# A change to a kernel

A Trainium2 kernel in raw Bass. Each change is traced through the code before it is run; then its result is given, and at the end why.

## The inputs

From the reference program:

~~~python
D_MODEL = 1024
BATCH = 1
SEQ = 512
DEPTH = 1
ATTN_HEADS = 8
ATTN_HEAD_DIM = 64
ATTN_WIDTH = ATTN_HEADS * ATTN_HEAD_DIM
HGRN_HEADS = 8
HGRN_HEAD_DIM = 64
HGRN_WIDTH = HGRN_HEADS * HGRN_HEAD_DIM
MIX_WIDTH = ATTN_WIDTH + HGRN_WIDTH
IN_SIZES = (ATTN_WIDTH, ATTN_WIDTH, ATTN_WIDTH, HGRN_WIDTH, HGRN_WIDTH, HGRN_WIDTH, HGRN_WIDTH)
IN_WIDTH = sum(IN_SIZES)
MOBA_BLOCK = 256
MOBA_TOPK = 3
Q_BLOCK = 64
HGRN_CHUNK = 64
N_BUCKETS = 32
MAX_DISTANCE = 128
N_GROUPS = 4
EXPERTS_PER_GROUP = 4
N_EXPERTS = N_GROUPS * EXPERTS_PER_GROUP
EXPERT_TOPK = 2
D_EXPERT = 512
LN_EPS = 1e-5
RMS_EPS = 1e-6
DEEPNORM_ALPHA = (2.0 * DEPTH) ** 0.25
DEEPNORM_BETA = (8.0 * DEPTH) ** -0.25
kernel_name = 'hybrid_moba_hgrn2_hiermoe_deepnorm'
_drawn_inputs = setup_inputs
def setup_inputs(seed: int = 0) -> dict:
    key = jax.random.key(seed)
    ks = jax.random.split(key, 20)
    f32 = jnp.float32
    nrm = lambda k, shape: jax.random.normal(k, shape, f32)
    beta = DEEPNORM_BETA
    col_scale = jnp.concatenate([jnp.full((s,), sc, f32) for s, sc in
                                 zip(IN_SIZES, (1.0, 1.0, beta, 1.0, 1.0, beta, 1.0))])
    return {
        'x': nrm(ks[0], (BATCH, SEQ, D_MODEL)),
        'w_in': nrm(ks[1], (DEPTH, D_MODEL, IN_WIDTH)) * D_MODEL ** -0.5 * col_scale,
        't5_bias': nrm(ks[2], (N_BUCKETS, ATTN_HEADS)) * 0.5,
        'hgrn_lb_logits': nrm(ks[3], (DEPTH + 1, HGRN_WIDTH)) * 0.5,
        'hgrn_norm_w': 1.0 + 0.01 * nrm(ks[4], (DEPTH, HGRN_WIDTH)),
        'w_o': nrm(ks[5], (DEPTH, MIX_WIDTH, D_MODEL)) * MIX_WIDTH ** -0.5 * beta,
        'ln1_g': 1.0 + 0.01 * nrm(ks[6], (DEPTH, D_MODEL)),
        'ln1_b': 0.01 * nrm(ks[7], (DEPTH, D_MODEL)),
        'w_group': nrm(ks[8], (DEPTH, D_MODEL, N_GROUPS)) * D_MODEL ** -0.5,
        'b_group': 0.01 * nrm(ks[9], (DEPTH, N_GROUPS)),
        'w_expert': nrm(ks[10], (DEPTH, N_GROUPS, D_MODEL, EXPERTS_PER_GROUP)) * D_MODEL ** -0.5,
        'b_expert': 0.01 * nrm(ks[11], (DEPTH, N_GROUPS, EXPERTS_PER_GROUP)),
        'w_gate': nrm(ks[12], (DEPTH, N_EXPERTS, D_MODEL, D_EXPERT)) * D_MODEL ** -0.5,
        'w_up': nrm(ks[13], (DEPTH, N_EXPERTS, D_MODEL, D_EXPERT)) * D_MODEL ** -0.5,
        'w_down': nrm(ks[14], (DEPTH, N_EXPERTS, D_EXPERT, D_MODEL)) * D_EXPERT ** -0.5 * beta,
        'ln2_g': 1.0 + 0.01 * nrm(ks[15], (DEPTH, D_MODEL)),
        'ln2_b': 0.01 * nrm(ks[16], (DEPTH, D_MODEL)),
    }
def setup_inputs(seed=0):
    import zlib
    import numpy as np
    out = dict(_drawn_inputs(seed))
    spreads = {}
    factors = {'t5_bias': 3.17,
     'hgrn_lb_logits': 2.69,
     'hgrn_norm_w': 8.0,
     'ln1_g': 4.435,
     'ln1_b': 4.144,
     'b_group': 8.0,
     'b_expert': 8.0,
     'ln2_g': 5.722,
     'ln2_b': 5.715}
    for name, (base, spread) in spreads.items():
        noise = np.random.default_rng([zlib.crc32(name.encode()), seed]).standard_normal(out[name].shape)
        drawn = base * np.exp(spread * noise) if base else spread * noise
        out[name] = jnp.asarray(drawn.astype(out[name].dtype))
    for name, factor in factors.items():
        out[name] = (out[name] * factor).astype(out[name].dtype)
    return out
~~~

## The kernel

This version passes the check below. Parts that the changes do not touch are left out, as marked.

~~~python
import math
from contextlib import ExitStack
import numpy as np
import concourse.bass as bass
from concourse import mybir
F32 = mybir.dt.float32
F32R = mybir.dt.float32r
BF16 = mybir.dt.bfloat16
I32 = mybir.dt.int32
U32 = mybir.dt.uint32
ALU = mybir.AluOpType
ACT = mybir.ActivationFunctionType
AX = mybir.AxisListType
P = 128
SEQ, D, WIDTH, HEADS, DH = 512, 1024, 512, 8, 64
T = SEQ // P
# ... lines 17 to 21 left out
NG, EPG, NE, DE = 4, 4, 16, 512
# ... lines 23 to 33 left out
EARLY = 4
UNIT = 2048
RING = 12
# ... lines 37 to 45 left out
C_ID, C_TRI, C_ONE = 0, P, 2 * P
# ... lines 47 to 79 left out
    half = N_BUCKETS // 2
# ... lines 81 to 87 left out
def build(nc, t, out):
    with ExitStack() as ctx:
        def sb(name, shape, dt=F32):
            return ctx.enter_context(nc.sbuf_tensor(name, shape, dt))
        def sem(name):
            return ctx.enter_context(nc.semaphore(name))
        def sems(name, n):
            return [sem(f"{name}{i}") for i in range(n)]
# ... lines 96 to 100 left out
        ring = sb("ring", [P, RING, UNIT])
# ... lines 102 to 116 left out
        ident = cst[:, C_ID:C_ID + P]
        tri = cst[:, C_TRI:C_TRI + P]
        ones = cst[:, C_ONE:C_ONE + P]
        def flat(slot):
            return ring[:, slot, :]
        x_tok = ring[:, 10:12, :].rearrange("p a (b d) -> p (a b) d", d=D)
        hq = flat(3).rearrange("p (a s) -> p a s", a=PAIRS)
        hk = flat(4).rearrange("p (a s) -> p a s", a=PAIRS)
        hb = flat(5).rearrange("p (a s) -> p a s", a=PAIRS)
        wlev = [flat(n).rearrange("p (a s) -> p a s", a=PAIRS) for n in LEVEL_SLOTS]
        qe = flat(8).rearrange("p (a s) -> p a s", a=PAIRS)
        logf = flat(9).rearrange("p (a s) -> p a s", a=PAIRS)
        ke_tok = flat(9).rearrange("p (i c) -> p i c", i=T)
        amat = flat(10).rearrange("p (g n) -> p g n", g=4)
        hv = flat(11).rearrange("p (i c) -> p i c", i=T)
        mix_r = flat(3).rearrange("p (i c) -> p i c", i=T)
# ... lines 133 to 135 left out
        aq = flat(5).rearrange("p (a s) -> p a s", a=PAIRS)
# ... lines 137 to 139 left out
        av = flat(7).rearrange("p (i c) -> p i c", i=T)
        strips = ring[:, 8:10, :].rearrange("p a (h n) -> p (a h) n", n=SEQ)
# ... lines 142 to 144 left out
        x_res = ring[:, 9:11, :].rearrange("p a (b d) -> p (a b) d", d=D)
        lng = flat(11)[:, 0:D]
        lnb = flat(11)[:, D:2 * D]
        x1_out = ring[:, 0:2, :].rearrange("p a (b d) -> p (a b) d", d=D)
# ... lines 149 to 162 left out
        f_x1 = ring[:, 3:5, :].rearrange("p a (b d) -> p (a b) d", d=D)
        f_g, f_b = flat(5)[:, 0:D], flat(5)[:, D:2 * D]
# ... lines 165 to 178 left out
        def p_buf(h, i):
            return flat(10 + h % 2)[:, o_off(i):o_off(i) + P * (i + 1)]
        def pt_buf(h, i):
            if h % 2 == 0:
                return flat(4)[:, o_off(i):o_off(i) + P * (i + 1)]
            if i < 3:
                return flat(10)[:, 1280 + o_off(i):1280 + o_off(i) + P * (i + 1)]
# ... lines 186 to 193 stand in the diff
        lbm = small[:, 8:12]
        lbe = small[:, 12:20].rearrange("p (r a) -> p r a", r=2)
        lbs = small[:, 20:24]
        lb = small[:, 24:28]
        oml = small[:, 28:32]
        noml = small[:, 32:36]
# ... lines 200 to 207 left out
        rstd = small[:, 288:292]
# ... lines 209 to 212 left out
        eps_fin = small[:, 320:321]
        w_now = small[:, 322:324]
        last_row = small[:, 324:325]
        zsum = small[:, 326:334]
        nmu = small[:, 334:338]
        ssq = small[:, 338:342]
        warm = small[:, 342:343]
# ... lines 220 to 232 left out
        s_ident, s_const, s_lb, s_small = sem("s_ident"), sem("s_const"), sem("s_lb"), sem("s_small")
        s_x, s_piece, s_zeros = sems("s_xin", 2), sems("s_piece", 4), sem("s_zeros")
        s_raw = sems("s_raw", RING)
        s_hi, s_lo, s_used = sem("s_hi"), sem("s_lo"), sem("s_used")
        s_hifirst, s_lofirst = sem("s_hifirst"), sem("s_lofirst")
        s_xt, s_xthi, s_xtlo = sem("s_xt"), sem("s_xthi"), sem("s_xtlo")
        s_bank, s_evac = sem("s_bank"), sem("s_evac")
        s_dve, s_pool = sem("s_dve"), sem("s_pool")
        s_lbready, s_lnf, s_kk, s_scan = sem("s_lbready"), sem("s_lnf"), sem("s_kk"), sem("s_scan")
        s_eb, s_d, s_ed, s_qe, s_ke = sem("s_eb"), sem("s_d"), sem("s_ed"), sem("s_qe"), sem("s_ke")
        s_w, s_qz, s_zero = sem("s_w"), sem("s_qz"), sem("s_zero")
        s_ket, s_ketok, s_kv, s_state = sem("s_ket"), sem("s_ketok"), sem("s_kv"), sem("s_state")
        s_prod, s_copied, s_qkhi, s_qklo, s_av = sem("s_prod"), sem("s_copied"), sem("s_qkhi"), sem("s_qklo"), sem("s_av")
        s_sq, s_ms, s_sqrt, s_gate = sem("s_sq"), sem("s_ms"), sem("s_sqrt"), sem("s_gate")
        s_tab, s_strip, s_stripsb, s_stripd, s_strips = sem("s_tab"), sem("s_strip"), sem("s_stripsb"), sem("s_stripd"), sem("s_strips")
        s_score, s_logit, s_prob, s_pt, s_ptsb, s_pv, s_mixa = sem("s_score"), sem("s_logit"), sem("s_prob"), sem("s_pt"), sem("s_ptsb"), sem("s_pv"), sem("s_mixa")
        s_mixt, s_mixthi, s_mixtlo = sem("s_mixt"), sem("s_mixthi"), sem("s_mixtlo")
        s_router, s_wsum, s_part, s_logt = sem("s_router"), sem("s_wsum"), sem("s_part"), sem("s_logt")
        s_wo, s_xres, s_lnw, s_var, s_std, s_x1 = sem("s_wo"), sem("s_xres"), sem("s_lnw"), sem("s_var"), sem("s_std"), sem("s_x1")
        s_x1out, s_x1t, s_x1tsb, s_logits, s_wr = sem("s_x1out"), sem("s_x1t"), sem("s_x1tsb"), sem("s_logits"), sem("s_wr")
        s_inter, s_rgated, s_mixr, s_flag = sem("s_inter"), sem("s_rgated"), sem("s_mixr"), sem("s_flag")
        s_cent, s_x1last, s_finlast, s_rexp, s_mask, s_pos, s_addr = sem("s_cent"), sem("s_x1last"), sem("s_finlast"), sem("s_rexp"), sem("s_mask"), sem("s_pos"), sem("s_addr")
        s_xtlofirst = sem("s_xtlofirst")
        s_onehot, s_placed, s_rec = sem("s_onehot"), sem("s_placed"), sem("s_rec")
        s_pads, s_slotw, s_slots = sem("s_pads"), sem("s_slotw"), sem("s_slots")
        s_out, s_x1n, s_rneed = sem("s_out"), sem("s_x1n"), sem("s_rneed")
        s_st1, s_st2, s_bn, s_res = sem("s_st1"), sem("s_st2"), sem("s_bn"), sem("s_res")
        s_slotd = sem("s_slotd")
        s_xg = sems("s_xg", 2)
        s_et, s_ethi, s_etlo = sem("s_et"), sem("s_ethi"), sem("s_etlo")
        s_silu, s_h, s_ht, s_hthi, s_htlo = sem("s_silu"), sem("s_h"), sem("s_ht"), sem("s_hthi"), sem("s_htlo")
        s_y = sem("s_y")
        s_yout = sems("s_yout", 2)
        s_ov = {n: sem(f"s_ov_{n}") for n in ("turn", "free", "idx", "w", "xg", "xt", "xtsb", "gu", "silu", "h", "ht", "htsb", "y", "ysb", "yout", "acc")}
        s_wnow, s_acc, s_ylast, s_ylo = sem("s_wnow"), sem("s_acc"), sem("s_ylast"), sem("s_ylo")
        s_comb, s_zsum, s_nmu, s_rstd = sem("s_comb"), sem("s_zsum"), sem("s_nmu"), sem("s_rstd")
        s_xo, s_lolast = sem("s_xo"), sem("s_lolast")
        w_in = t["w_in"].rearrange("(k p) (b n) -> p k b n", p=P, n=WIDTH)
        w_o = t["w_o"].rearrange("(k p) d -> p k d", p=P)
        wg = t["w_gate"].rearrange("e (p k) f -> e p (k f)", p=P)
        wu = t["w_up"].rearrange("e (p k) f -> e p (k f)", p=P)
        wd = t["w_down"].rearrange("e (p c) d -> e p (c d)", p=P)
        def bank(b, n=512):
            return psum[:, b, 0:n]
        def banks(b, n):
            return psum[:, b:b + n, :].rearrange("p b n -> p (b n)")
# ... lines 279 to 284 left out
        def _(sp):
            def mixer_unit(u):
                if u >= MIX_RING:
                    sp.wait_ge(s_lo, u - MIX_RING + 1)
                dst = ring[:, u % MIX_RING, :]
# ... lines 290 to 296 left out
            sp.dma_start(x_tok[:, :, 0:D // 2], x_in[:, :, 0:D // 2]).then_inc(s_x[0], 16)
            sp.dma_start(ident, t["c_main"][:, C_ID:C_ID + P]).then_inc(s_ident, 16)
            for k in range(4):
                sp.dma_start(ring[:, 0, k * WIDTH:(k + 1) * WIDTH], w_in[:, k, BLOCKS[0], :]).then_inc(s_piece[k], 16)
            sp.dma_start(x_tok[:, :, D // 2:D], x_in[:, :, D // 2:D]).then_inc(s_x[1], 16)
# ... lines 302 to 332 left out
            def expert_unit(m, e_g, e_d, slot):
                kind, half = m
                src, e = {"g": (wg, e_g), "u": (wu, e_g), "d": (wd, e_d)}[kind]
                sp.dma_start(ring[:, slot, :], src[bass.ds(e, 1), :, half * UNIT:(half + 1) * UNIT].rearrange("a p n -> (a p) n")).then_inc(s_raw[slot], 16)
            sp.wait_ge(s_pv, NU)
            sp.dma_start(x_res, t["x"].rearrange("(i p) d -> p i d", p=P)).then_inc(s_xres, 16)
            sp.dma_start(lng, t["ln1_g"].broadcast_to((P, D))).then_inc(s_lnw, 16)
            sp.dma_start(lnb, t["ln1_b"].broadcast_to((P, D))).then_inc(s_lnw, 16)
# ... lines 341 to 349 left out
            for i in range(2):
                sp.wait_ge(s_x1, i + 1)
# ... lines 352 to 357 left out
            sp.wait_ge(s_x1, T - 1)
# ... lines 359 to 364 left out
            sp.wait_ge(s_cent, T)
# ... lines 366 to 385 left out
                kind = step[(n - 4) % 6]
                if s == NE:
                    kind = [("d", 0), ("d", 1)][n - (4 + 6 * (NE - 1))]
                sp.wait_ge(s_lo, n + 7)
                expert_unit(kind, s, s - 1, (n + 3) % RING)
            sp.wait_ge(s_lo, MIX_UNITS + 6 * NE - RING + 4)
# ... lines 392 to 397 stand in the diff
            load_sums(s_xo)
            sp.wait_ge(s_flag, 2)
            over = sp.value_load(over_i[0:1, 0:1], min_val=0, max_val=1)
            with sp.If(over > 0):
                sp.wait_ge(s_lo, MIX_UNITS + 6 * NE)
                sp.wait_ge(s_slotw, 16 * 2 * T)
                ov_slots = slot_dram.rearrange("(r p e) c -> r e p c", p=P, e=NE)
                with sp.Fori(0, ROUNDS) as r:
                    with sp.Fori(0, NE) as e:
                        sp.wait_ge(s_ov["free"], r * NE + e + 1)
                        sp.dma_start(ov_rec[:, :], ov_slots[bass.ds(r + 1, 1), bass.ds(e, 1), :, :].rearrange("a b p c -> (a b p) c")).then_inc(s_ov["idx"], 16)
                        for q in range(6):
                            sp.dma_start(ring[:, OV_SLOTS[q], :], (wg, wu, wd)[q // 2][bass.ds(e, 1), :, (q % 2) * UNIT:(q % 2 + 1) * UNIT].rearrange("a p n -> (a p) n")).then_inc(s_ov["w"], 16)
# ... lines 411 to 423 stand in the diff
            pool.wait_ge(s_small, 16 * 3)
            pool.wait_ge(s_scan, PAIRS)
            b_ch = hb.rearrange("p a (c s) -> p (a c) s", s=CH)
            pool.tensor_tensor(wlev[1].rearrange("p a (c s) -> p (a c) s", s=CH), b_ch,
                               b_ch[:, :, CH - 1:CH].broadcast_to((P, PAIRS * NCH, CH)), ALU.subtract).then_inc(s_d, 1)
            for l, m in enumerate(LEVELS):
                if l == 1:
# ... lines 431 to 449 left out
            def gather(e):
                index = first[:, e, 0:1] if e < EARLY else slots[:, e, 0:1]
                if e >= 2:
                    pool.wait_ge(s_et, e - 1)
                pool.indirect_dma_start(out=xg[:, e % 2, :], out_offset=None, in_=x1_dram,
                                        in_offset=bass.IndirectOffsetOnAxis(ap=index.bitcast(U32), axis=0)).then_inc(s_xg[e % 2], 16)
# ... lines 456 to 461 left out
            gather(0)
            pool.wait_ge(s_slots, 2)
            gather(1)
            pool.wait_ge(s_pads, 16 * (SEQ // P))
            pool.wait_ge(s_addr, 2)
            for n in range(2 * T):
                if n == 5:
                    pool.wait_ge(s_slots, 3)
                    gather(2)
                if n == 7:
                    gather(3)
                scatter_record(n)
            pool.wait_ge(s_slotw, 16 * 2 * T)
            pool.dma_start(slots[:, :, :], slot_dram[0:P * NE, :].rearrange("(p e) r -> p e r", e=NE)).then_inc(s_slotd, 16)
            pool.wait_ge(s_slotd, 16)
            def weight_column(e):
                pool.tensor_copy(w_now[:, e % 2:e % 2 + 1], weight_of(slots[:, e, 2:3])).then_inc(s_wnow, 1)
            def add_rows(index, b, done):
# ... lines 480 to 491 stand in the diff
                    pool.wait_ge(s_yout[(e - 1) % 2], 16 * ((e - 1) // 2 + 1))
                add_rows(slots[:, e, 1:2], e % 2, s_yout[e % 2])
                if e + 2 < NE - 1:
                    weight_column(e + 2)
            pool.wait_ge(s_flag, 2)
            over = pool.value_load(over_i[0:1, 0:1], min_val=0, max_val=1)
            with pool.If(over > 0):
                pool.wait_ge(s_yout[0], 16 * (NE // 2))
                pool.sem_inc(s_ov["free"], 1)
                with pool.Fori(0, ROUNDS * NE) as i:
                    pool.wait_ge(s_ov["idx"], 16 * i + 16)
                    pool.sem_inc(s_ov["turn"], 1)
                    pool.indirect_dma_start(out=xg[:, 0, :], out_offset=None, in_=x1_dram,
                                            in_offset=bass.IndirectOffsetOnAxis(ap=ov_rec[:, 0:1].bitcast(U32), axis=0)).then_inc(s_ov["xg"], 16)
                    pool.wait_ge(s_ov["ysb"], i + 1)
                    pool.sem_inc(s_ov["turn"], 1)
# ... lines 508 to 513 stand in the diff
                pe.matmul(dst, lh, rh, start=first, stop=False, skip_group_check=True)
                pe.matmul(dst, lh, rl, start=False, stop=False, skip_group_check=True)
                return pe.matmul(dst, ll, rh, start=False, stop=last, skip_group_check=True)
            def keep_warm(n, b, operand=ident):
                half = operand.bitcast(BF16)
                for _ in range(n):
                    pe.matmul(psum[:, b, 0:2 * P], half[:, 0:P], half, start=True, stop=True, skip_group_check=True)
            pe.wait_ge(s_zeros, 1)
            keep_warm(24, 3, misc[:, 0:P])
            pe.wait_ge(s_ident, 16)
            def x_transpose(k):
                if k >= 4:
                    pe.wait_ge(s_xtlo, k - 3)
                for i in range(T):
                    last = pe.transpose(psum[:, 4 + k % 4, i * P:(i + 1) * P], x_tok[:, i, k * P:(k + 1) * P], ident)
# ... lines 529 to 533 left out
            def first_unit():
                for k in range(4):
# ... lines 536 to 541 left out
                    for j in range(4):
                        ws = slice(k * WIDTH + j * P, k * WIDTH + (j + 1) * P)
                        ins = three(bank(j), w_hi[:, 0, ws], w_lo[:, 0, ws], act_hi[:, k, :], act_lo[:, k, :], k == 0, False)
                ins.then_inc(s_used, 1)
            def project(n):
                by_channel = BLOCKS[n] in (0, 1, 3, 4)
                for h in range(2):
# ... lines 549 to 556 left out
                    for j in range(4):
                        if h == 0 and n >= 1:
                            pe.wait_ge(s_evac, 4 * (n - 1) + j + 1)
                        for kk in range(4):
# ... lines 561 to 565 left out
                            if by_channel:
                                ins = three(bank(j), w_hi[:, w, ws], w_lo[:, w, ws], act_hi[:, k, :], act_lo[:, k, :], first, last)
                            else:
                                ins = three(bank(j), act_hi[:, k, ts], act_lo[:, k, ts], w_hi[:, w, wr_], w_lo[:, w, wr_], first, last)
                            if kk == 3 and j == 3:
                                ins.then_inc(s_used, 1)
                            elif kk == 3 and h == 1:
                                ins.then_inc(s_bank, 1)
                            between(u, 4 * j + kk)
            def key_transpose(i):
# ... lines 576 to 580 left out
                for a in range(PAIRS):
                    last = pe.transpose(psum[:, 6 + i % 2, a * P:(a + 1) * P], wlev[1][:, a, i * P:(i + 1) * P], ident)
# ... lines 583 to 683 left out
            def scores(n):
# ... lines 685 to 691 left out
                for m, (q, k) in enumerate(passes):
                    for par in range(2):
                        rows = slice(64 * par, 64 * par + 64)
                        last = pe.matmul(psum[:, 4 + par, ks], q[rows, h // 2, qs], k[rows, h // 2, ks], start=(m == 0), stop=(m == 2),
                                         skip_group_check=True)
# ... lines 697 to 757 left out
            def logit_parts(i, chunks=range(KD)):
                pe.wait_ge(s_x1tsb, i + 1 + (i == T - 1 and chunks[-1] >= 4))
                for k in chunks:
                    g = k % 4
                    last = pe.matmul(psum[32 * g:32 * g + 32, 2 * i, 0:P], w_cent[:, k, :], yt[:, i, k, :], start=(k < 4), stop=(k >= 4),
                                     skip_group_check=True)
                if chunks[-1] == KD - 1:
                    last.then_inc(s_part, 1)
            def logits(i):
                pe.wait_ge(s_logt, i + 1)
                pe.matmul(psum[:, 2 * i + 1, 0:NL], logit_t[:, i, :], cst[:, C_FOLD:C_FOLD + NL], start=True, stop=True,
                          skip_group_check=True).then_inc(s_logits, 1)
# ... lines 770 to 789 left out
            for i in range(2):
                for half in range(2):
                    ins = wo_part(0, i, half)
            ins.then_inc(s_used, 1)
            for i in range(T - 1):
                for q in range(1, WO_UNITS):
                    for half in range(2):
                        ins = wo_part(q, i, half)
                        if q == WO_UNITS - 1:
                            ins.then_inc(s_wo, 1)
# ... lines 800 to 807 left out
            for half in range(2):
                for q in range(1, WO_UNITS):
                    ins = wo_part(q, T - 1, half)
# ... lines 811 to 816 left out
                ins.then_inc(*((s_wo, 1) if half == 0 else (s_used, 3)))
# ... lines 818 to 825 left out
            for gap in range(1, T + 1):
                last = pe.matmul(psum[:, 7, gap * NE:(T + 1) * NE], ones_b[:, :], msk_b[:, 0:(T + 1 - gap) * NE], start=(gap == 1), stop=False,
                                 skip_group_check=True)
# ... lines 829 to 846 left out
            def in_unit(dst, b, half, v0, j):
                pe.wait_ge(s_lo, MIX_UNITS + v0 + 1 + 12 * j)
                w = v0 % WBUF
                for kk in range(4):
                    k = 4 * half + kk
                    xs = slice(k * P, (k + 1) * P)
# ... lines 853 to 890 left out
            for half in range(2):
                for k in range(4 * half, 4 * half + 4):
                    last = pe.transpose(psum[:, half, (k % 4) * P:(k % 4 + 1) * P], xg[:, 0, k::KD], ident)
# ... lines 894 to 901 left out
            for e in range(2, EARLY):
# ... lines 903 to 918 left out
            for dhalf in range(2):
                for c in range(4):
# ... lines 921 to 923 left out
                    hs, ws = slice(c * P, (c + 1) * P), slice((c % 2) * D + dhalf * 512, (c % 2) * D + dhalf * 512 + 512)
                    last = three(bank(5 + dhalf), h_hi[:, hs], h_lo[:, hs], w_hi[:, w, ws], w_lo[:, w, ws], c == 0, c == 3)
                last.then_inc(s_ylast, 1)
            with pe.If(over > 0):
                pe.wait_ge(s_ylo, 2)
                with pe.Fori(0, ROUNDS * NE) as i:
                    pe.wait_ge(s_ov["xg"], 16 * i + 16)
                    for k in range(KD):
                        last = pe.transpose(psum[:, k // 4, (k % 4) * P:(k % 4 + 1) * P], xg[:, 0, k::KD], ident)
                    last.then_inc(s_ov["xt"], 1)
                    pe.wait_ge(s_ov["xtsb"], i + 1)
                    pe.wait_ge(s_ov["w"], 16 * 6 * i + 16 * 6)
                    for which in range(2):
                        for k in range(KD):
                            last = pe.matmul(bank(2 + which), flat(6)[:, k * P:(k + 1) * P],
                                             ring[:, OV_SLOTS[2 * which + k // 4], (k % 4) * DE:(k % 4 + 1) * DE], start=(k == 0), stop=(k == KD - 1))
                    last.then_inc(s_ov["gu"], 1)
                    pe.wait_ge(s_ov["h"], i + 1)
                    for c in range(4):
                        last = pe.transpose(psum[:, 4, c * P:(c + 1) * P], hh[:, c::4], ident)
                    last.then_inc(s_ov["ht"], 1)
                    pe.wait_ge(s_ov["htsb"], i + 1)
                    for dhalf in range(2):
                        for c in range(4):
                            last = pe.matmul(bank(5 + dhalf), flat(7)[:, c * P:(c + 1) * P],
                                             ring[:, OV_SLOTS[4 + c // 2], (c % 2) * D + dhalf * 512:(c % 2) * D + dhalf * 512 + 512],
# ... lines 950 to 962 stand in the diff
                act.wait_ge(s_raw[u % MIX_RING], 16 * (u // MIX_RING) + (16 if u % MIX_RING else 0))
                if u >= WBUF:
                    act.wait_ge(s_used, u - WBUF + 1)
                act.activation(w_hi[:, u % WBUF, :], ring[:, u % MIX_RING, :], ACT.Copy).then_inc(s_hi, 1)
            def bank_done(n, j):
                if j == 3:
# ... lines 969 to 971 left out
            def level(l):
                m = LEVELS[l]
                act.wait_ge(s_d, l + 2)
                v = flat(LEVEL_SLOTS[l]).rearrange("p (n s) -> p n s", s=2 * m)
                act.activation(v[:, :, 0:m], v[:, :, 0:m], ACT.Exp, scale=-1.0).then_inc(s_ed, 1)
                act.activation(v[:, :, m:2 * m], v[:, :, m:2 * m], ACT.Exp).then_inc(s_ed, 1)
            def squares(i):
# ... lines 979 to 981 left out
                act.activation(sq, bank(4 + i % 2), ACT.Square).then_inc(s_sq, 1)
            def x_hi(k):
                act.wait_ge(s_xt, k + 1)
                act.activation(act_hi[:, k, :], bank(4 + k % 4), ACT.Copy).then_inc(s_xthi, 1)
            for k in range(4):
# ... lines 987 to 989 left out
                act.activation(w_hi[:, 0, part], ring[:, 0, part], ACT.Copy).then_inc(s_hifirst if k < 3 else s_hi, 1)
# ... lines 991 to 1002 left out
            for a in range(PAIRS):
                act.activation(logf[:, a, :], qe[:, a, :], ACT.Ln, scale=oml[:, a:a + 1], bias=lb[:, a:a + 1]).then_inc(s_lnf, 1)
            hi(4)
            for half in range(2):
                act.wait_ge(s_strip, half + 1)
                n = 512 if half == 0 else P
                act.activation(strip_sb[:, 512 * half:512 * half + n], psum[0:HEADS, 7 - half, 0:n], ACT.Copy, scale=-1.0).then_inc(s_stripsb, 1)
# ... lines 1010 to 1012 left out
            act.activation(flat(8), flat(5), ACT.Exp).then_inc(s_eb, 1)
# ... lines 1014 to 1016 left out
            act.activation(flat(6), flat(6), ACT.Exp, scale=-1.0).then_inc(s_ed, 1)
# ... lines 1018 to 1022 left out
            for i in range(T):
                act.wait_ge(s_ket, i + 1)
                act.activation(ke_tok[:, i, :], bank(6 + i % 2), ACT.Copy).then_inc(s_ketok, 1)
            level(1)
            hi(7)
            for j in range(4):
                bank_done(2, j)
                act.activation(hv[:, j, :], bank(j), ACT.Copy).then_inc(s_evac, 1)
# ... lines 1031 to 1041 left out
            for j in range(4):
                bank_done(4, j)
                act.activation(aq[:, j, :].rearrange("p (i q) -> p i q", q=P), turned(bank(j)), ACT.Copy, scale=-SCALE).then_inc(s_evac, 1)
# ... lines 1045 to 1047 left out
            for j in range(4):
                bank_done(5, j)
                act.activation(av[:, j, :], bank(j), ACT.Copy).then_inc(s_evac, 1)
# ... lines 1051 to 1056 left out
            for a in range(PAIRS):
                act.activation(aq_hi[:, a, :], aq[:, a, :], ACT.Copy).then_inc(s_qkhi, 1)
            hi(15)
            act.wait_ge(s_ms, T + 1)
            act.activation(rs, ms, ACT.Sqrt).then_inc(s_sqrt, 1)
            for a in range(PAIRS):
                bank_done(6, a)
                act.activation(ak_hi[:, a, :], bank(a), ACT.Copy).then_inc(s_qkhi, 1)
            def probs(n):
                h, i = unit(n)
                act.wait_ge(s_logit, n + 1)
                col = h * T + i
                act.activation(p_buf(h, i), p_buf(h, i), ACT.Exp, scale=-1.0, bias=nmax[:, col:col + 1], accum_out=psums[:, col:col + 1]).then_inc(s_prob, 1)
            def pt_copy(n):
# ... lines 1071 to 1074 left out
                act.activation(pt_buf(h, i), psum[:, 6 + n % 2, 0:P * (i + 1)], ACT.Copy).then_inc(s_ptsb, 1)
            def mix_hi(n):
# ... lines 1077 to 1079 left out
                act.activation(act_hi[:, k, :].rearrange("p (i q) -> p i q", q=P), src, ACT.Copy).then_inc(s_mixthi, 1)
# ... lines 1081 to 1096 left out
            def ehi(v0, j):
# ... lines 1098 to 1101 left out
                act.activation(w_hi[:, v0 % WBUF, :], ring[:, slot, :], ACT.Copy).then_inc(s_hi, 1)
            act.wait_ge(s_zeros, 3)
            def deviation(i):
                act.wait_ge(s_var, i + 1)
                act.activation(rstd[:, i:i + 1], mv[:, i, 1:2], ACT.Sqrt, bias=eps_ln).then_inc(s_std, 1)
            def yt_copy(i):
                act.wait_ge(s_x1t, i + 1)
                act.activation(yt[:, i, :, :].rearrange("p k t -> p (k t)"), banks(2 * i, 2), ACT.Copy).then_inc(s_x1tsb, 1)
            def yt_half(half):
                act.wait_ge(s_x1t, T + half)
                act.activation(yt[:, T - 1, 4 * half:4 * half + 4, :].rearrange("p k t -> p (k t)"), bank(2 * (T - 1) + half), ACT.Copy).then_inc(s_x1tsb, 1)
            def logit_copy(i):
                act.wait_ge(s_part, i + 1)
                act.activation(logit_t[:, i, :], psum[:, 2 * i, 0:P], ACT.Copy).then_inc(s_logt, 1)
# ... lines 1116 to 1127 left out
            def xt_hi(e, b):
                act.wait_ge(s_et, e + 1)
                act.activation(e_hi[:, b, :], banks(0, 2), ACT.Copy).then_inc(s_ethi, 1)
# ... lines 1131 to 1133 left out
            def ht_hi(s):
                act.wait_ge(s_ht, s)
                act.activation(h_hi, bank(4), ACT.Copy).then_inc(s_hthi, 1)
            def y_out(e, b, v0, j, first=False):
# ... lines 1138 to 1141 left out
                act.activation(yb[:, b, :], banks(5, 2), ACT.Copy, scale=w_now[:, b:b + 1]).then_inc(s_y, 1)
            def first_out(v0):
                act.wait_ge(s_used, MIX_UNITS + v0)
                act.activation(yb[:, 0, :], banks(5, 2), ACT.Copy).then_inc(s_y, 1)
# ... lines 1146 to 1163 left out
            act.activation(e_hi[:, 0, 0:512], bank(0), ACT.Copy).then_inc(s_x1tsb, 1)
            act.wait_ge(s_et, 1)
            act.activation(e_hi[:, 0, 512:1024], bank(1), ACT.Copy).then_inc(s_ethi, 1)
# ... lines 1167 to 1171 left out
            ehi(6, 0)
            step(1, 0)
            step(2, 0)
            with act.Fori(0, NE // 2 - 2) as j:
                step(3, j)
                step(4, j)
            step(NE - 1, 0, following=False, ahead=False)
# ... lines 1179 to 1186 stand in the diff
                act.activation(y_hi[:, half, :], bank(5 + half), ACT.Copy, scale=weight_of(slots[:, NE - 1, 2:3])).then_inc(s_y, 1)
            with act.If(over > 0):
                act.wait_ge(s_yout[0], 16 * (NE // 2))
                with act.Fori(0, ROUNDS * NE) as i:
                    act.wait_ge(s_ov["xt"], i + 1)
                    act.activation(flat(6)[:, 0:D], banks(0, 2), ACT.Copy).then_inc(s_ov["xtsb"], 1)
                    act.wait_ge(s_ov["gu"], i + 1)
                    act.activation(gs, bank(2), ACT.Silu).then_inc(s_ov["silu"], 1)
                    act.wait_ge(s_ov["ht"], i + 1)
                    act.activation(flat(7)[:, 0:512], bank(4), ACT.Copy).then_inc(s_ov["htsb"], 1)
                    act.wait_ge(s_ov["y"], i + 1)
# ... lines 1198 to 1210 stand in the diff
            def link(ins):
                links[0] += 1
                ins.then_inc(s_dve, 1)
                dve.wait_ge(s_dve, links[0])
            def lo(u):
                dve.wait_ge(s_hi, u + 1)
                if u >= WBUF:
                    dve.wait_ge(s_used, u - WBUF + 1)
                dve.tensor_tensor(w_lo[:, u % WBUF, :], ring[:, u % MIX_RING, :], w_hi[:, u % WBUF, :].bitcast(F32), ALU.subtract).then_inc(s_lo, 1)
            dve.memset(misc[:, 0:P], 0.0).then_inc(s_zeros, 1)
            dve.memset(tab[N_BUCKETS:N_BUCKETS + 1, :], -BIG).then_inc(s_flag, 1)
            dve.memset(eps_ln, LN_EPS).then_inc(s_zeros, 1)
            dve.memset(eps_rms, RMS_EPS).then_inc(s_zeros, 1)
            dve.memset(eps_fin, LN_EPS / ALPHA ** 2).then_inc(s_zeros, 1)
# ... lines 1225 to 1227 left out
            for k in range(4):
# ... lines 1229 to 1234 left out
                dve.tensor_tensor(w_lo[:, 0, part], ring[:, 0, part], w_hi[:, 0, part].bitcast(F32), ALU.subtract).then_inc(s_lofirst, 1)
# ... lines 1236 to 1245 left out
            link(dve.tensor_tensor(lbs, lbe[:, 0, :], lbe[:, 1, :], ALU.add))
# ... lines 1247 to 1249 left out
            link(dve.tensor_scalar(oml, lb, -1.0, 1.0, ALU.mult, ALU.add))
# ... lines 1251 to 1253 left out
            for a in range(PAIRS):
                dve.wait_ge(s_evac, a + 1)
                dve.wait_ge(s_lbready, 2)
                dve.tensor_scalar(hk[:, a, :], qe[:, a, :], noml[:, a:a + 1], oml[:, a:a + 1], ALU.mult, ALU.add).then_inc(s_kk, 1)
            lo(4)
            for a in range(PAIRS):
                dve.wait_ge(s_lnf, a + 2)
                dve.tensor_tensor_scan(hb[:, a, :], cst[:, C_SCAN:C_SCAN + SEQ], logf[:, a, :], 0.0, ALU.mult, ALU.add).then_inc(s_scan, 1)
            dve.memset(misc[:, 0:1024], 0.0).then_inc(s_zero, 1)
            dve.memset(flat(10), 0.0).then_inc(s_zero, 1)
# ... lines 1264 to 1268 left out
            dve.tensor_tensor(flat(6), flat(6), flat(4), ALU.mult).then_inc(s_ke, 1)
            def decayed_keys(l):
# ... lines 1271 to 1273 left out
                v, k = view(flat(LEVEL_SLOTS[l])), view(flat(4))
# ... lines 1275 to 1284 left out
            def keep(g):
# ... lines 1286 to 1297 left out
                for par in range(2):
                    dst = amat[:, 2 * (a // 2) + par, (a % 2) * 256:(a % 2) * 256 + 256].rearrange("p (i n s) -> p i n s", i=T, s=2 * m)[:, :, :, m:2 * m]
                    src = bank(4 + g % 4, 256).rearrange("p (i h n t) -> p i h n t", i=T, h=2, t=m)[:, :, par, :, :]
                    ins = dve.copy_predicated(dst, mask, src)
                ins.then_inc(s_copied, 1)
            def advance(c):
# ... lines 1304 to 1316 left out
                for hh2 in range(2):
# ... lines 1318 to 1321 left out
                    ins = dve.tensor_tensor(nxt, nxt, kv, ALU.add)
                    if hh2 == 0:
                        ins.then_inc(s_st2, 1)
                ins.then_inc(s_state, 1)
            def gated(i):
                dve.wait_ge(s_sq, i + 1)
                dve.tensor_reduce(ms[:, 8 * i:8 * i + 8], sq.rearrange("p (h v) -> p h v", v=DH), AX.X, ALU.add).then_inc(s_ms, 1)
# ... lines 1329 to 1340 left out
            dve.tensor_tensor(flat(8), flat(8), flat(3), ALU.mult).then_inc(s_qe, 1)
# ... lines 1342 to 1368 left out
            dve.tensor_scalar(ms, ms, 1.0 / DH, RMS_EPS, ALU.mult, ALU.add).then_inc(s_ms, 1)
# ... lines 1370 to 1379 left out
            for i in range(T):
                dve.wait_ge(s_rgated, i + 1)
                scale = rs[:, 8 * i:8 * i + 8].rearrange("p (h a) -> p h a", a=1).broadcast_to((P, HEADS, DH))
                r_i = mix_r[:, i, :].rearrange("p (h v) -> p h v", v=DH)
                dve.tensor_tensor(r_i, r_i, scale, ALU.mult).then_inc(s_mixr, 1)
# ... lines 1385 to 1389 left out
            def centred_router():
                dve.wait_ge(s_wsum, 1)
                for r in range(2):
                    part = psum[:, 3, r * KD * NL:(r + 1) * KD * NL].rearrange("p (k n) -> p n k", k=KD)
                    dve.tensor_reduce(w_sum[:, r], part, AX.X, ALU.add).then_inc(s_router, 1)
# ... lines 1395 to 1397 left out
                dve.scalar_tensor_tensor(out=w_cent[:, :, 0:NL], in0=total, scalar=-1.0 / D, in1=wg_b[:, 0], op0=ALU.mult, op1=ALU.add).then_inc(s_router, 1)
                dve.tensor_tensor(l_bias[:, 0, :], w_sum[:, 1, :], rbias, ALU.add).then_inc(s_router, 1)
            for n in range(NU):
# ... lines 1401 to 1407 left out
                dve.tensor_tensor_reduce(p_buf(h, i), psum[:, 4 + n % 2, 0:w], strips[:, h, SEQ - w:SEQ], 1.0, 3.0e38,
                                         ALU.add, ALU.min, nmax[:, h * T + i:h * T + i + 1]).then_inc(s_logit, 1)
            dve.wait_ge(s_prob, NU)
            link(dve.reciprocal(prec, psums))
            def mix_scaled(i):
                dve.wait_ge(s_pv, NU - 2 * T + 2 * i + 2)
                scale = prec.rearrange("p (h i a) -> p i h a", i=T, a=1)[:, i, :, :].broadcast_to((P, HEADS, DH))
                dve.tensor_tensor(mix_a[:, i, :].rearrange("p (h v) -> p h v", v=DH), bank(i).rearrange("p (h v) -> p h v", v=DH),
                                  scale, ALU.mult).then_inc(s_mixa, 1)
# ... lines 1417 to 1432 left out
            def elo(v0, j):
# ... lines 1434 to 1436 left out
                dve.tensor_tensor(w_lo[:, v0 % WBUF, :], ring[:, slot, :], w_hi[:, v0 % WBUF, :].bitcast(F32), ALU.subtract).then_inc(s_lo, 1)
            dve.wait_ge(s_xres, 16)
            dve.wait_ge(s_lnw, 32)
            def norm_tail(y, x, i, g, b):
                dve.scalar_tensor_tensor(out=x, in0=y, scalar=mv[:, i, 0:1], in1=g, op0=ALU.subtract, op1=ALU.mult).then_inc(s_cent, 1)
                dve.wait_ge(s_std, i + 1)
                link(dve.reciprocal(rstd[:, i:i + 1], rstd[:, i:i + 1]))
                dve.wait_ge(s_cent, i + 1)
                dve.scalar_tensor_tensor(out=x, in0=x, scalar=rstd[:, i:i + 1], in1=b, op0=ALU.mult, op1=ALU.add).then_inc(s_x1, 1)
            def residual(i, half):
# ... lines 1447 to 1450 left out
                xs = x_res[:, i, 512 * half:512 * half + 512]
                dve.scalar_tensor_tensor(out=xs, in0=xs, scalar=ALPHA, in1=bank(2 * i + half), op0=ALU.mult, op1=ALU.add).then_inc(s_res, 1)
                dve.wait_ge(s_res, 2 * i + half + 1)
                dve.bn_stats(bst[:, i, half, :], xs).then_inc(s_bn, 1)
# ... lines 1455 to 1474 left out
            dve.scalar_tensor_tensor(out=last_out, in0=last_in, scalar=mv[:, T - 1, 0:1], in1=lng, op0=ALU.subtract, op1=ALU.mult).then_inc(s_cent, 1)
# ... lines 1476 to 1478 left out
            dve.wait_ge(s_cent, T)
            dve.scalar_tensor_tensor(out=last_out, in0=last_out, scalar=rstd[:, T - 1:T], in1=lnb, op0=ALU.mult, op1=ALU.add).then_inc(s_x1last, 1)
# ... lines 1481 to 1523 left out
            dve.tensor_reduce(r_x[:, :, NG:NG + 1], r_d, AX.X, ALU.add).then_inc(s_rneed, 1)
# ... lines 1525 to 1542 left out
            def xt_lo(e, b):
                dve.wait_ge(s_ethi, e + 1)
                dve.tensor_tensor(e_lo[:, b, :], banks(0, 2), e_hi[:, b, :].bitcast(F32), ALU.subtract).then_inc(s_etlo, 1)
# ... lines 1546 to 1573 left out
            slots_of(2, EARLY, 6)
# ... lines 1575 to 1586 left out
            def last_lo(part):
                v0 = 6 * NE - 1
                cols = slice(part * D, (part + 1) * D)
                return dve.tensor_tensor(w_lo[:, v0 % WBUF, cols], ring[:, (v0 + 3) % RING, cols],
                                         w_hi[:, v0 % WBUF, cols].bitcast(F32), ALU.subtract)
# ... lines 1592 to 1600 left out
            over = dve.value_load(over_i[0:1, 0:1], min_val=0, max_val=1)
            dve.wait_ge(s_slotd, 16)
            link(dve.tensor_copy(last_row, slots[:, NE - 1, 1:2]))
            dve.wait_ge(s_lnw, 80)
            dve.tensor_scalar(hot_last, token_no, last_row, None, ALU.is_equal).then_inc(s_onehot, 1)
            def y_low(half):
                dve.wait_ge(s_y, NE + half)
# ... lines 1608 to 1624 stand in the diff
            y_low(0)
            y_low(1)
            with dve.If(over > 0):
                with dve.Fori(0, ROUNDS * NE) as i:
                    dve.wait_ge(s_ov["silu"], i + 1)
                    dve.tensor_tensor(hh, bank(3), gs, ALU.mult).then_inc(s_ov["h"], 1)
# ... lines 1631 to 1662 stand in the diff
    "w_o": (D, D), "ln1_g": (1, D), "ln1_b": (1, D), "w_group": (D, NG), "b_group": (1, NG), "w_expert": (NG, D, EPG),
    "b_expert": (1, NE), "w_gate": (NE, D, DE), "w_up": (NE, D, DE), "w_down": (NE, DE, D), "ln2_g": (1, D), "ln2_b": (1, D),
}
def kernel(**inputs):
    import concourse.bacc as bacc
    from concourse.bass_utils import run_bass_kernel_spmd as run
    nc = bacc.Bacc("TRN2", target_bir_lowering=False, num_devices=1)
# ... lines 1670 to 1676 left out
    out = nc.dram_tensor("out", (SEQ, D), F32, kind="ExternalOutput").ap()
    build(nc, t, out)
    return run(nc, [arrays], core_ids=[0]).results[0]["out"].reshape(1, SEQ, D)
~~~

## The check

Each version is built for the chip and then run in the instruction-level simulator with its race detector on. The run must end, and the outputs must be finite and agree with the reference within bounds. A version can fail by a data race, a semaphore race, a deadlock, NaN or inf, wrong values, a read of memory that it has not written, or a refusal by the build. The simulator fills memory that was never written with NaN and refuses most reads of bytes that still belong to an earlier tile.

## Change 1, to the kernel above

~~~diff
--- before.py
+++ after.py
@@ -186,8 +186,11 @@
             return flat(4)[:, 1280:1280 + P * (i + 1)]
         token_no = flat(6)[:, 0:SEQ]
         square = flat(7)[:, 0:D]
+        f_out = ring[:, 8:10, :].rearrange("p a (b d) -> p (a b) d", d=D)
         hot_last = act_hi[:, 7, :]
         y_hi, y_lo = act_hi[:, 5:7, :], act_lo[:, 5:7, :]
+        def last_bank(half, i):
+            return (0, 1, 2, 3, 7, 5, 6, 4)[4 * half + i]
         def weight_of(record):
             return record.bitcast(F32)
         lb2 = small[:, 0:8].rearrange("p (r a) -> p r a", r=2)
@@ -392,6 +395,8 @@
             sp.dma_start(f_g, t["ln2_g"].broadcast_to((P, D))).then_inc(s_lnw, 16)
             sp.dma_start(f_b, t["ln2_b"].broadcast_to((P, D))).then_inc(s_lnw, 16)
             sp.dma_start(token_no, t["c_main"][:, C_TOKEN:C_TOKEN + SEQ]).then_inc(s_lnw, 16)
+            sp.wait_ge(s_lnw, 80)
+            sp.dma_start(out[0:P, :], f_b).then_inc(s_lnw, 16)
             def load_sums(done):
                 return sp.dma_start(f_x1, acc_dram[0:SEQ, :].rearrange("(i p) d -> p i d", p=P)).then_inc(done, 16)
             sp.wait_ge(s_yout[0], 16 * (NE // 2))
@@ -411,13 +416,13 @@
                 sp.wait_ge(s_ov["yout"], 16 * ROUNDS * NE)
                 sp.wait_ge(s_xo, 16)
                 load_sums(s_ov["acc"])
-            for i in range(T - 1):
-                sp.wait_ge(s_x1, T - 1 + i + 1)
-                sp.dma_start(out[i * P:(i + 1) * P, :], f_x1[:, i, :]).then_inc(s_out, 16)
+            for i in range(1, T - 1):
+                sp.wait_ge(s_x1, T - 1 + i)
+                sp.dma_start(out[i * P:(i + 1) * P, :], f_out[:, i, :]).then_inc(s_out, 16)
             for half in range(2):
                 sp.wait_ge(s_finlast, half + 1)
                 cols = slice(half * D // 2, (half + 1) * D // 2)
-                sp.dma_start(out[(T - 1) * P:, cols], f_x1[:, T - 1, cols]).then_inc(s_out, 16)
+                sp.dma_start(out[(T - 1) * P:, cols], f_out[:, T - 1, cols]).then_inc(s_out, 16)
             sp.wait_ge(s_out, 16 * (T + 1))
         @block.gpsimd
         def _(pool):
@@ -480,12 +485,13 @@
                 pool.indirect_dma_start(out=acc_dram, out_offset=bass.IndirectOffsetOnAxis(ap=index.bitcast(U32), axis=0),
                                         in_=yb[:, b, :], in_offset=None, compute_op=ALU.add).then_inc(done, 16)
             weight_column(1)
+            gather(EARLY)
             pool.wait_ge(s_acc, 16 * (T + 1))
             pool.wait_ge(s_y, 1)
             pool.tensor_scalar(yb[:, 0, :], yb[:, 0, :], weight_of(slots[:, 0, 2:3]), None, ALU.mult).then_inc(s_wnow, 1)
             pool.wait_ge(s_wnow, 2)
             for e in range(NE - 1):
-                if EARLY <= e + 2 < NE:
+                if EARLY < e + 2 < NE:
                     gather(e + 2)
                 pool.wait_ge(s_y, e + 1)
                 if e >= 1:
@@ -508,6 +514,9 @@
                     add_rows(ov_rec[:, 1:2], 0, s_ov["yout"])
                     pool.wait_ge(s_ov["yout"], 16 * i + 16)
                     pool.sem_inc(s_ov["free"], 1)
+            pool.wait_ge(s_lnw, 96)
+            pool.wait_ge(s_x1n, 1)
+            pool.dma_start(out[0:P, :], f_out[:, 0, :], accum_op=ALU.add).then_inc(s_out, 16)
         @block.tensor
         def _(pe):
             def three(dst, lh, ll, rh, rl, first, last, done=None):
@@ -950,13 +959,20 @@
                                              start=(c == 0), stop=(c == 3))
                     last.then_inc(s_ov["y"], 1)
                 pe.wait_ge(s_ov["ysb"], ROUNDS * NE)
+                pe.wait_ge(s_ov["acc"], 16)
             pe.wait_ge(s_onehot, EARLY + 1)
             for half in range(2):
                 pe.wait_ge(s_ylo, half + 1)
                 for i in range(T):
-                    to = bank((0, 1, 2, 3, 4, 7, 5, 6)[4 * half + i])
+                    to = bank(last_bank(half, i))
                     pe.matmul(to, hot_last[:, i * P:(i + 1) * P], y_hi[:, half, :], start=True, stop=False, skip_group_check=True)
-                    pe.matmul(to, hot_last[:, i * P:(i + 1) * P], y_lo[:, half, :], start=False, stop=True, skip_group_check=True).then_inc(s_comb, 1)
+                    ins = pe.matmul(to, hot_last[:, i * P:(i + 1) * P], y_lo[:, half, :], start=False, stop=(i < T - 1), skip_group_check=True)
+                    if i < T - 1:
+                        ins.then_inc(s_comb, 1)
+            pe.wait_ge(s_xo, 16)
+            for half in range(2):
+                ins = pe.matmul(bank(last_bank(half, T - 1)), ident, f_x1[:, T - 1, 512 * half:512 * half + 512], start=False, stop=True, skip_group_check=True)
+            ins.then_inc(s_comb, 1)
         @block.scalar
         def _(act):
             def hi(u):
@@ -1179,8 +1195,6 @@
             ht_hi(NE)
             act.wait_ge(s_flag, 2)
             over = act.value_load(over_i[0:1, 0:1], min_val=0, max_val=1)
-            act.wait_ge(s_zeros, 4)
-            act.activation(warm, eps_fin, ACT.Sqrt)
             act.wait_ge(s_slotd, 16)
             for half in range(2):
                 act.wait_ge(s_ylast, half + 1)
@@ -1198,13 +1212,27 @@
                     act.activation(yb[:, 0, :], banks(5, 2), ACT.Copy, scale=weight_of(ov_rec[:, 2:3])).then_inc(s_ov["ysb"], 1)
             def spread(i):
                 act.wait_ge(s_nmu, i + 1)
-                act.activation(square, f_x1[:, i, :], ACT.Square, bias=nmu[:, i:i + 1], accum_out=ssq[:, i:i + 1]).then_inc(s_sq, 1)
-                act.wait_ge(s_sq, T + i + 1)
+                z = f_x1[:, i, :] if i < T - 1 else banks(last_bank(0, i), 2)
+                act.activation(square, z, ACT.Square, bias=nmu[:, i:i + 1], accum_out=ssq[:, i:i + 1]).then_inc(s_sq, 1)
+                act.wait_ge(s_sq, T + i + 1 + (i == T - 1))
                 act.activation(rstd[:, i:i + 1], ssq[:, i:i + 1], ACT.Sqrt, scale=1.0 / D, bias=eps_fin).then_inc(s_std, 1)
+            def last_mean():
+                act.wait_ge(s_comb, 2 * (T - 1) + 1)
+                act.activation(square, banks(last_bank(0, T - 1), 2), ACT.Copy, accum_out=zsum[:, 2 * T - 2:2 * T - 1]).then_inc(s_sq, 1)
+                act.wait_ge(s_sq, 2 * T)
+                act.activation(nmu[:, T - 1:T], zsum[:, 2 * T - 2:2 * T - 1], ACT.Copy, scale=-1.0 / D).then_inc(s_nmu, 1)
+            def scaled(i):
+                act.wait_ge(s_rstd, i + 1)
+                act.wait_ge(s_cent, T + i + 1)
+                act.activation(f_out[:, i, :], f_out[:, i, :], ACT.Copy, scale=rstd[:, i:i + 1]).then_inc(s_x1n, 1)
+            act.wait_ge(s_zeros, 4)
+            act.activation(warm, eps_fin, ACT.Sqrt)
             spread(0)
             spread(1)
+            scaled(0)
             spread(2)
-            spread(3)
+            last_mean()
+            spread(T - 1)
         @block.vector
         def _(dve):
             links = [0]
@@ -1608,17 +1636,17 @@
                 dve.scalar_tensor_tensor(out=y_lo[:, half, :], in0=bank(5 + half), scalar=weight_of(slots[:, NE - 1, 2:3]),
                                          in1=y_hi[:, half, :].bitcast(F32), op0=ALU.mult, op1=ALU.subtract).then_inc(s_ylo, 1)
             def add_last(half, i):
-                dve.wait_ge(s_comb, 4 * half + i + 1)
+                dve.wait_ge(s_comb, (T - 1) * half + i + 1)
                 xs = f_x1[:, i, 512 * half:512 * half + 512]
                 col = 2 * i + half
-                dve.tensor_tensor_reduce(xs, bank((0, 1, 2, 3, 4, 7, 5, 6)[4 * half + i]), xs, 1.0, 0.0, ALU.add, ALU.add, zsum[:, col:col + 1]).then_inc(s_zsum, 1)
+                dve.tensor_tensor_reduce(xs, bank(last_bank(half, i)), xs, 1.0, 0.0, ALU.add, ALU.add, zsum[:, col:col + 1]).then_inc(s_zsum, 1)
             def centre(i):
-                dve.wait_ge(s_zsum, T + i + 1)
+                dve.wait_ge(s_zsum, T - 1 + i + 1)
                 dve.tensor_scalar(nmu[:, i:i + 1], zsum[:, 2 * i:2 * i + 1], zsum[:, 2 * i + 1:2 * i + 2], -1.0 / D, ALU.add, ALU.mult).then_inc(s_nmu, 1)
             def gained(i):
                 dve.wait_ge(s_nmu, i + 1)
-                dve.wait_ge(s_sq, T + i + 1)
-                dve.scalar_tensor_tensor(out=f_x1[:, i, :], in0=f_x1[:, i, :], scalar=nmu[:, i:i + 1], in1=f_g, op0=ALU.add, op1=ALU.mult).then_inc(s_cent, 1)
+                z = f_x1[:, i, :] if i < T - 1 else banks(last_bank(0, i), 2)
+                dve.scalar_tensor_tensor(out=f_out[:, i, :], in0=z, scalar=nmu[:, i:i + 1], in1=f_g, op0=ALU.add, op1=ALU.mult).then_inc(s_cent, 1)
             def inverse(i):
                 dve.wait_ge(s_std, T + i + 1)
                 dve.reciprocal(rstd[:, i:i + 1], rstd[:, i:i + 1]).then_inc(s_rstd, 1)
@@ -1631,32 +1659,31 @@
                 dve.wait_ge(s_ov["acc"], 16)
             dve.wait_ge(s_xo, 16)
             dve.wait_ge(s_lnw, 64)
-            for i in range(T):
+            for i in range(T - 1):
                 add_last(0, i)
-            add_last(1, 0)
-            centre(0)
-            add_last(1, 1)
-            centre(1)
-            add_last(1, 2)
-            centre(2)
+            for i in range(T - 1):
+                add_last(1, i)
+                centre(i)
             gained(0)
             inverse(0)
-            add_last(1, 3)
-            centre(3)
             def finished(i):
                 dve.wait_ge(s_rstd, i + 1)
                 dve.wait_ge(s_cent, T + i + 1)
-                y = f_x1[:, i, :]
+                y = f_out[:, i, :]
                 dve.scalar_tensor_tensor(out=y, in0=y, scalar=rstd[:, i:i + 1], in1=f_b, op0=ALU.mult, op1=ALU.add).then_inc(s_x1, 1)
-            for i in range(1, T):
-                gained(i)
-                inverse(i)
-                finished(i - 1)
+            gained(1)
+            inverse(1)
+            gained(2)
+            finished(1)
+            inverse(2)
+            finished(2)
+            gained(T - 1)
+            inverse(T - 1)
             dve.wait_ge(s_rstd, T)
             dve.wait_ge(s_cent, 2 * T)
             for half in range(2):
                 xs = slice(512 * half, 512 * half + 512)
-                y = f_x1[:, T - 1, xs]
+                y = f_out[:, T - 1, xs]
                 dve.scalar_tensor_tensor(out=y, in0=y, scalar=rstd[:, T - 1:T], in1=f_b[:, xs], op0=ALU.mult, op1=ALU.add).then_inc(s_finlast, 1)
 SHAPES = {
     "x": (SEQ, D), "w_in": (D, 7 * WIDTH), "t5_bias": (N_BUCKETS, HEADS), "hgrn_lb_logits": (2, WIDTH), "hgrn_norm_w": (1, WIDTH),
~~~

### Trace

1. Hunks in order.
- Names: `f_out` is ring slots 8 and 9; `last_bank` gives half 0 banks 0,1,2,3 and half 1 banks 7,5,6,4.
- SP: one more `s_lnw` wait and a DMA of `f_b` to `out[0:P]`; stores for tokens 1, 2 and 3 read `f_out`; `s_x1` waits shift.
- Pool: `gather(EARLY)` moves ahead of the loop; a final accumulating DMA into `out[0:P]` counts on `s_out`.
- PE: waits for `s_ov["acc"]` in the overflow branch; token tile 3 gets `f_x1` added by an identity matmul into banks 3 and 4; `s_comb` is renumbered.
- ACT: `warm` moves; `spread` may read PSUM; `last_mean` and `scaled` are new.
- DVE: `add_last` and `centre` cover tiles 0 to 2; `gained` writes `f_out` and loses its `s_sq` wait; `finished(0)` goes.

2. Are slots 8 and 9 free? `last_lo` uses slot `(v0 + 3) % RING`. Unit 89 sits in 92 % 12 = 8, unit 90 in slot 9, and unit 95 in slot 2. Nothing printed loads 8 or 9 afterwards in the main path. Their last readers are ACT's `ehi` and DVE's `elo`; `gained`, the writer, runs on DVE much later, behind `s_comb`. In the overflow branch, `dve.wait_ge(s_ov["acc"], 16)` stands before `gained`. The storage is free.

3. `s_lnw`: lng and lnb give 32, f_g 48, f_b 64, token_no 80. `sp.wait_ge(s_lnw, 80)` needs all five, and the new DMA is issued only afterwards, so 96 has one meaning. DVE's waits for 80 and 64 cannot be met early by it. Pool's `wait_ge(s_lnw, 96)` orders the accumulate after the landed `f_b` rows, which the Trainium skill's DMA page requires for an accumulating DMA. It is issued from gpsimd, where accumulate is allowed, fp32 to fp32. Rows 0 to 127 have no other writer.

4. `s_out`: SP gives 16 for i=1, 16 for i=2 and 32 for the two halves; Pool gives 16. The sum is 80 = 16*(T+1), so the final wait needs every one of them.

5. `s_x1`: phase one leaves 3. `finished(1)` makes 4 and `finished(2)` makes 5. SP waits for T-1+1=4 and T-1+2=5. These agree.

6. `s_x1n` is declared already, and no printed line uses it before `scaled`. Whether a left-out line increments it is not visible. On the printed lines, `scaled(0)` is the first increment, and Pool's wait for 1 orders the read of `f_out[:, 0, :]`.

7. Pool's `gather(4)` waits `s_et` ≥ 3 and overwrites `xg[:, 0]`, last holding expert 2. Its index `slots[:, 4, 0:1]` is ready after `s_slotd`. Could this wait block the weight of expert 0? The third transpose needs gathers 0 to 2, all issued. `y_out` for expert 2 needs `s_yout[0]`, but that output follows expert 2's transpose. The wait inside `y_out` for expert 1 is left out; its output belongs to the step that also works on expert 2, and nothing printed puts it ahead of the transpose. The loop then skips e=2 (`EARLY < 4` is false) and resumes with gather(5) at e=3. The order of gathers is unchanged.

8. PE banks. Half 0 goes to 0,1,2,3. Half 1 goes to 7,5,6,4 and waits for `s_ylo` 2, so ACT and DVE have finished reading banks 5 and 6. Bank 4 held the last hidden transpose, whose copies were consumed by the last down matmuls. The identity matmul uses `start=False` on banks 3 and 4, whose whole 512 columns were written by their start=True matmuls, so it adds. Its operands are both fp32 in SBUF. `pe.wait_ge(s_xo, 16)` covers the load, and DVE changes only `f_x1` tiles 0 to 2.

9. `s_comb`: three from half 0, three from half 1 and one final give 7. `add_last(1, 2)` waits for 6, `last_mean` for 2*3+1=7. `s_zsum`: `centre(0)` waits for 4, after three half-0 sums and `add_last(1, 0)`; `centre(2)` waits for 6. Correct.

10. ACT counts. `s_sq` starts at T=4; spreads 0, 1, 2 give 5, 6, 7; `last_mean` gives 8 and waits for 8; `spread(3)` gives 9 and waits for 4+3+1+1=9. `s_nmu` gets 1, 2, 3 from DVE and then 4 from ACT; ACT passed `s_nmu` ≥ 3 in `spread(2)`, so the fourth increment is ordered. The `zsum` column 6 is written by ACT and read by ACT behind `s_sq` 8.

11. Deadlock? `scaled(0)` needs `s_rstd` 1 and `s_cent` 5. DVE reaches `inverse(0)` needing `s_std` 5 from `spread(0)`, already issued. `inverse(1)` needs 6, from `spread(1)`, ahead of `scaled(0)`. `inverse(2)` needs 7 from `spread(2)`, which follows `scaled(0)`, already free. `inverse(3)` needs 8. No cycle.

12. The removed `dve.wait_ge(s_sq, T + i + 1)`: is it still needed? It protected `f_x1` against an in-place overwrite while ACT squared it. For i=0 to 2, `gained` now writes `f_out`, so both engines only read SBUF, and that closes.

13. For i=3 the source is `banks(last_bank(0, 3), 2)`, that is PSUM banks 3 and 4, all 128 partitions, for both engines. ACT in `spread(3)` waits `s_nmu` ≥ 4, then squares it. DVE in `gained(3)` waits the same `s_nmu` ≥ 4, then runs `scalar_tensor_tensor` with `in0=z`. DVE's preceding waits reach only `s_rstd` 3, `s_cent` 7 and `s_std` 7. Neither instruction waits on the other: `inverse(3)` waits for `s_std` 8 only after `gained(3)`.

14. Do the two overlap? ACT's second copy in `last_mean` releases both at once, and each then streams 1024 elements starting at bank 3. The Trainium skill's PSUM page counts a ScalarE read against a VectorE read of one bank and quadrant as PSUM_COLLISION, reads with reads included, returning wrong data. Elsewhere in the printed code, shared PSUM reads are chained, for example `y_low` waits on `s_y` and `xt_lo` on `s_ethi`. Here the chain is gone.

15. Other pairs. `last_mean` reads banks 3 and 4, DVE's `add_last` reads 0, 1, 2, 5, 6 and 7, which is disjoint. PE's last write to 3 and 4 precedes `s_comb` 7. In-place `finished` on `f_out` tiles 1 and 2 waits for `s_cent` 6 and 7. The halves of tile 3 wait for `s_cent` 8 and `s_rstd` 4.

16. Weighing: counts, slots and the accumulate close. The open place is the unordered pair of PSUM reads in `spread(T - 1)` and `gained(T - 1)`, released by the same increment. The values would otherwise be right, so the main doubt is whether the detector treats two reads as a conflict. The forecast is a bank conflict on banks 3 and 4.

Verdict before the run: it fails with a data race (chance of passing: 42 in 100).

### Result

The version failed with a semaphore race.

~~~text
SemaphoreRace: SP (I-357) increments semaphore 208:s_out from 16 to 32 and is not ordered after Pool (I-5277)'s wait for it >= 16, which can be met by Pool (I-629) (incremented it to 16) and also by this update: on hardware the wait may pass after either.
~~~

## Trying a fix

The message concerns `s_out`. Pool's I-629 raised it to 16, Pool's I-5277 waits for 16, and SP's I-357 raises it from 16 to 32 without being ordered after that wait. On the printed lines Pool's only increment of `s_out` is the new accumulating DMA, and no printed Pool line waits on it. I-5277 is likely a closing wait that the build adds for Pool's own DMAs. Step 4 added up 80 but did not ask whose 16 comes first: SP's store of tile 1 can supply it instead. The change's `.then_inc(s_out, 16)` on Pool set this off. The repair must keep Pool's completion off SP's counter. `s_slotd` serves: its one printed increment is Pool's and is awaited by Pool before the accumulate, and no further semaphore is needed.

~~~diff
--- before.py
+++ after.py
@@ -424,5 +424,6 @@
                 cols = slice(half * D // 2, (half + 1) * D // 2)
                 sp.dma_start(out[(T - 1) * P:, cols], f_out[:, T - 1, cols]).then_inc(s_out, 16)
-            sp.wait_ge(s_out, 16 * (T + 1))
+            sp.wait_ge(s_out, 16 * T)
+            sp.wait_ge(s_slotd, 32)
         @block.gpsimd
         def _(pool):
@@ -517,5 +518,5 @@
             pool.wait_ge(s_lnw, 96)
             pool.wait_ge(s_x1n, 1)
-            pool.dma_start(out[0:P, :], f_out[:, 0, :], accum_op=ALU.add).then_inc(s_out, 16)
+            pool.dma_start(out[0:P, :], f_out[:, 0, :], accum_op=ALU.add).then_inc(s_slotd, 16)
         @block.tensor
         def _(pe):
~~~

SP alone now raises `s_out`, to 16 + 16 + 32 = 64 = 16 * T. The accumulate takes `s_slotd` from 16 to 32 after Pool's own wait for 16, so it is ordered after the increment that every wait for 16 counts. A left-out use of `s_slotd` could upset this. The unordered reads of banks 3 and 4 from steps 13 and 14 remain and may be the next fault shown, which is the larger doubt. Chance of passing: 72 in 100.

The patched version failed with a data race.

~~~text
PsumBankConflict: PSUM bank conflict (core 0): DVE READ(psum) and the earlier Activation READ(psum) both use PSUM bank 3, partitions 0-31, and nothing orders them: the earlier instruction is Activation instruction #351 and engine DVE is only synchronized with Activation instructions through #350. Two engines may not access one 2048-byte PSUM bank within the same 32-partition quadrant at the same time, reads included and whether or not their bytes overlap (here partitions 0-127 on Activation and 0-127 on DVE): the bank is one single-ported RAM per partition and the hardware does not arbitrate. On trn2 the NEFF runs to completion and NRT reports TRAINIUM_NC_ERROR_TYPE_PSUM_COLLISION (NRT_EXEC_COMPLETED_WITH_ERR, code 1004), a colliding read can return corrupted data and a colliding Activation or DVE write is mostly dropped; measured for every pairing of a PE write, an Activation read or write and a DVE read or write in one block, clean across quadrants and across banks. Order the two with a semaphore wait, or put them on different banks. (neuron-cc's scheduler fences such pairs, in a p
~~~

### A second try, on top of the first

The first fault is gone: no race on `s_out` is reported, and a fault that it hid now shows. The message, cut at its end, names Activation #351 and a later DVE read, both in PSUM bank 3, with DVE synchronized only through #350. The counts fit steps 12 to 14: #350 is the copy in `last_mean` that raises `s_nmu` to 4, #351 the Square of `spread(T - 1)`, and the DVE read is `gained(T - 1)`; both take `banks(last_bank(0, i), 2)`. The change removed `dve.wait_ge(s_sq, T + i + 1)`, right for tiles 0 to 2, wrong for the tile left in PSUM. The wait must return for that tile at its new count: 4 + 3 + 1 + 1 = 9, or `T + i + 2`. It covers bank 4 too.

~~~diff
--- before.py
+++ after.py
@@ -1647,4 +1647,6 @@
             def gained(i):
                 dve.wait_ge(s_nmu, i + 1)
+                if i == T - 1:
+                    dve.wait_ge(s_sq, T + i + 2)
                 z = f_x1[:, i, :] if i < T - 1 else banks(last_bank(0, i), 2)
                 dve.scalar_tensor_tensor(out=f_out[:, i, :], in0=z, scalar=nmu[:, i:i + 1], in1=f_g, op0=ALU.add, op1=ALU.mult).then_inc(s_cent, 1)
~~~

Only the Square in `spread(T - 1)` brings `s_sq` to 9, so `gained(T - 1)` starts after that read of banks 3 and 4. The Square waits for `s_nmu` 4 and `s_sq` 8, neither of which needs `gained(T - 1)`, so no cycle arises. The other PSUM reads of the tail use disjoint banks or stand behind counts. What remains is a further hidden fault, such as in the accumulate into `out` or a left-out line. Chance of passing: 86 in 100.

The patched version passed the check.

The run confirms the two patches together, not each hunk alone, and the patched version was not run on a chip. Together they cure both faults. The second gives up the overlap of ACT's Square and DVE's `gained(T - 1)` on tile 3. "The wait must return" is too strong: the message also allows different banks. That I-5277 is a closing wait for Pool's own DMAs stays a guess, since no printed line shows it.

## Why change 1 failed

For a wait for at least a count, an increment that the wait did not count is safe when it is ordered after the wait, or after the increments that the wait counted. Pool's accumulate waits only for `s_lnw` and `s_x1n`, and SP's stores for `s_x1` and `s_finlast`, so SP's increments of `s_out` were ordered neither after Pool's increment nor after Pool's wait for 16, which the message names and no printed line shows. Before the change every printed increment of `s_out` came from SP, the engine that also waits for them.

The second fault has its own rule. Two engines must be kept apart per bank and quadrant, two reads included. Before the change tile 3 lay in `f_x1`, in SBUF, and `gained` waited for `s_sq` besides.

On a chip the harm of the first fault is unclear: SP's wait for 80 needs all five DMAs in full, and what Pool's own wait guards is not printed. The second can return wrong data and end the run with an error status.

The trace in hindsight. Step 4 stopped short. It added the increments to `16*(T+1)` and closed because "the final wait needs every one of them". That was right, but it shows only that SP's last wait is sound, not that a wait for a smaller count is. Step 16 is the false step: it said that the counts and the accumulate close and left the PSUM reads as the only open place. The printed code showed that Pool's DMA and SP's stores could finish in any order, but not Pool's wait for 16, so only the message shows the race in full. The Trainium skill's DMA page asks for a dedicated semaphore and warns about DMAs in flight that share one.

Steps 13 and 14 named a second, real fault, which the semaphore race hid. The run of the first try reported it, and so settled the doubt of step 16: the checker does treat two reads of one bank as a conflict. Step 12 was right for tiles 0 to 2. The patched version orders the two reads of tile 3.

To carry over. When a change moves one DMA of a counted group to another engine, check each wait on the semaphore, not only that the final sum is right: an increment that the wait does not count can meet it instead if it is ordered neither after the wait nor after the increments that it counts. When it moves an operand from SBUF to PSUM, check again every wait that it drops, because there two engines' reads of one bank and quadrant conflict as well.
